# Hybrid gated-linear and latent attention block with MLP and gated projection

A Trainium2 kernel in Tile, and a series of changes to it. Each change is traced through the code, then its result is given.

Four 512-token blocks are normalized, transposed on TensorE and multiplied by `w_in`, whose weights are split into high and low float32r parts and combined by the three matmuls of `mm3`. The results feed gated linear attention pieces, which run over 256-token units with 128-token chunks, and `mla_tile`, which writes queries, keys and values to the DRAM tiles `qd`, `kd` and `vd`. The attention phase then walks 8 heads by 4 query blocks with a precomputed maximum as shift, while the remaining linear-attention pieces are drained between its steps. Two halves of 1024 tokens follow with output projection, squared-ReLU MLP and the gated projection of `p`. All tiles come from pools in SBUF, PSUM and DRAM, and Tile derives every wait between engines and DMAs from the tile accesses.

## The kernel

This version passes the check below.

~~~python
import math
from contextlib import ExitStack
import numpy as np
import concourse.bass as bass
import concourse.tile as tile
from concourse import mybir
from concourse.masks import make_identity
from concourse._compat import with_exitstack
F32 = mybir.dt.float32
F32R = mybir.dt.float32r
BF16 = mybir.dt.bfloat16
I32 = mybir.dt.int32
U8 = mybir.dt.uint8
AF = mybir.ActivationFunctionType
ALU = mybir.AluOpType
AX = mybir.AxisListType
PSUM = bass.MemoryType.PSUM
DRAM = bass.MemoryType.DRAM
P = 128
S = 2048
D = 1024
NT = S // P
BLK = 512
NB = S // BLK
FF = 4096
PLE = 256
EPS = 1e-6
GH, GK, GV = 4, 64, 128
RANK = 16
TAU = 16.0
MH, NOPE, ROPE, MV = 8, 64, 32, 64
QK = NOPE + ROPE
QR, KVR = 256, 128
THETA = 10000.0
O_GQ, O_GK, O_GV, O_LOW, O_GR, O_C = 0, 256, 512, 1024, 1040, 1552
CW = QR + KVR + ROPE
NEG = -1e30
WW = 320
VW = 2 * MV + 2
@with_exitstack
def hymba_block(ctx, tc, x, p, positions, attn_norm, w_in, gla_gate_w2, gla_gate_b,
                gla_out_norm, mla_q_norm, mla_w_uq, mla_kv_norm, mla_w_ukv, qk_norm_q,
                qk_norm_k, w_out, mlp_norm, w_mlp_up, w_mlp_down, ple_norm, w_ple_gate,
                b_ple_gate, w_ple_proj, out):
    nc = tc.nc
    V, A, G, T = nc.vector, nc.scalar, nc.gpsimd, nc.tensor
    dma = nc.sync.dma_start
    x, p, out = x[0], p[0, 0], out[0]
    w_in, w_uq, w_ukv, w_o = w_in[0], mla_w_uq[0], mla_w_ukv[0], w_out[0]
    w_up, w_down, w_gate, w_proj = w_mlp_up[0], w_mlp_down[0], w_ple_gate[0], w_ple_proj[0]
    const = ctx.enter_context(tc.tile_pool(name="const", bufs=1))
    small = ctx.enter_context(tc.tile_pool(name="small", bufs=4))
    dram = ctx.enter_context(tc.tile_pool(name="dram", bufs=1, space=DRAM))
    psG = ctx.enter_context(tc.tile_pool(name="psG", bufs=2, space=PSUM))
    def ps_big():
        return psG.tile([P, 2, 512], F32, name="big")
    def ps_gp():
        return psG.tile([P, 2, 512], F32, name="big")[:, 0]
    def ps_tp():
        return psG.tile([P, 512], F32, name="tp", bufs=2)
    def ps_mm():
        return psG.tile([P, 512], F32, name="mm", bufs=2)
    qd = dram.tile([MH, QK, 2, S], F32, name="qd")
    kd = dram.tile([MH, QK, 2, S], F32, name="kd")
    vd = dram.tile([MH, P, NT, VW], F32, name="vd")
    mixd = dram.tile([8, P, S], F32, name="mixd")
    ident = const.tile([P, P], F32, name="ident")
    make_identity(nc, ident)
    y0_b = const.tile([P, 1], F32, name="y0_b")
    V.memset(y0_b, 0.5 * math.log(2.0) * (127.0 - 0.0430))
    Y0_S = -0.5 * math.log(2.0) / float(1 << 23)
    def split(hi, lo, src, gain=None):
        if gain is None:
            A.copy(out=hi, in_=src)
            V.tensor_tensor(out=lo, in0=src, in1=hi, op=ALU.subtract)
        else:
            A.activation(hi, src, AF.Copy, scale=gain)
            V.scalar_tensor_tensor(out=lo, in0=src, scalar=gain, in1=hi, op0=ALU.mult, op1=ALU.subtract)
    def mm3(o, a, b, first, last):
        T.matmul(o, lhsT=a[0], rhs=b[0], start=first, stop=False)
        T.matmul(o, lhsT=a[0], rhs=b[1], start=False, stop=False)
        T.matmul(o, lhsT=a[1], rhs=b[0], start=False, stop=last)
    def rstd_of(ss, n, shape):
        v = small.tile(shape, F32, name="rs_v")
        V.tensor_scalar(out=v, in0=ss, scalar1=1.0 / n, scalar2=EPS, op0=ALU.mult, op1=ALU.add)
        y = small.tile(shape, F32, name="rs_y")
        A.activation(y, v.bitcast(I32), AF.Exp, bias=y0_b, scale=Y0_S)
        for _ in range(3):
            a = small.tile(shape, F32, name="rs_a")
            V.tensor_tensor(out=a, in0=y, in1=y, op=ALU.mult)
            V.scalar_tensor_tensor(out=a, in0=a, scalar=-0.5, in1=v, op0=ALU.mult, op1=ALU.mult)
            r = small.tile(shape, F32, name="rs_y")
            V.scalar_tensor_tensor(out=r, in0=a, scalar=1.5, in1=y, op0=ALU.add, op1=ALU.mult)
            y = r
        return y
    def norm_rows(work, xt, gain=None, inplace=False):
        sq = work.tile([P, D], BF16, name="nsq", bufs=1)
        ss = small.tile([P, 1], F32, name="nss")
        A.activation(sq, xt, AF.Square, accum_out=ss)
        r = rstd_of(ss, D, [P, 1])
        n = xt if inplace else work.tile([P, D], F32, name="nrm")
        if gain is None:
            V.tensor_scalar(out=n, in0=xt, scalar1=r, scalar2=None, op0=ALU.mult)
        else:
            V.scalar_tensor_tensor(out=n, in0=xt, scalar=r, in1=gain, op0=ALU.mult, op1=ALU.mult)
        return n
    def gain_cols(pool, name, vec, n):
        g = pool.tile([P, n], F32, name=name)
        for k in range(n):
            dma(out=g[:, k:k + 1], in_=vec[k * P:(k + 1) * P].unsqueeze(1))
        return g
    pgl = ExitStack()
    ca = pgl.enter_context(tc.tile_pool(name="ca", bufs=1))
    gin = pgl.enter_context(tc.tile_pool(name="gin", bufs=3))
    gw = pgl.enter_context(tc.tile_pool(name="gw", bufs=1))
    pge = ExitStack()
    def rpool(name, bufs, st):
        return st.enter_context(tc.tile_pool(name=name, bufs=bufs, side="right", reuse_waits="tile"))
    xp = rpool("xp", 2, pge)
    nTp = rpool("nTp", 1, pge)
    wp = rpool("wp", 9, pge)
    rawp = rpool("rawp", 3, pge)
    ml = rpool("ml", 2, pge)
    def wload(srcs, n):
        raws = []
        for k in range(n):
            raw = rawp.tile([P, WW], F32, name="raw")
            o = 0
            for (c0, n_) in srcs:
                dma(out=raw[:, o:o + n_], in_=w_in[k * P:(k + 1) * P, c0:c0 + n_])
                o += n_
            raws.append(raw)
        return raws
    def wtiles(srcs, ahead=()):
        res = []
        o = sum(n_ for _, n_ in srcs)
        for k in range(8):
            if k < len(ahead):
                raw = ahead[k]
            else:
                raw = rawp.tile([P, WW], F32, name="raw")
                o = 0
                for (c0, n_) in srcs:
                    dma(out=raw[:, o:o + n_], in_=w_in[k * P:(k + 1) * P, c0:c0 + n_])
                    o += n_
            w = wp.tile([P, 2, WW], F32R, name="w")
            split(w[:, 0, :o], w[:, 1, :o], raw[:, :o], gain_a[:, k:k + 1])
            res.append((w[:, 0, :o], w[:, 1, :o]))
        return res
    def tmp(shape, nm):
        return gw.tile(shape, F32, name=nm, tag="tmp", bufs=6)
    x_ahead = []
    def load_x(tt):
        xt = xp.tile([P, D], F32, name="xt")
        dma(out=xt, in_=x[tt * P:(tt + 1) * P, :])
        x_ahead.append(xt)
    load_x(0)
    rows = tmp([14, P], "rows")
    V.memset(rows, 1.0)
    dma(out=rows[0:8], in_=attn_norm[0].rearrange("(k p) -> k p", p=P))
    wx0 = wload([(O_C, QR), (O_LOW, RANK), (O_C + QR + KVR, ROPE)], 3)
    load_x(1)
    dma(out=rows[8:10], in_=mla_q_norm[0].rearrange("(k p) -> k p", p=P))
    dma(out=rows[10:11], in_=mla_kv_norm)
    dma(out=rows[11:12], in_=gla_out_norm)
    dma(out=rows[12:13, 0:NOPE], in_=qk_norm_q[:, 0:NOPE])
    dma(out=rows[13:14, 0:NOPE], in_=qk_norm_k[:, 0:NOPE])
    cols = ca.tile([P, 14], F32, name="cols")
    pp = ps_tp()
    T.transpose(pp[:, 0:14], rows, ident[:14, :14])
    V.tensor_copy(out=cols, in_=pp[:, 0:14])
    V.tensor_scalar(out=cols[:, 11:12], in0=cols[:, 11:12], scalar1=0.5, scalar2=None, op0=ALU.mult)
    V.tensor_scalar(out=cols[0:QK, 12:13], in0=cols[0:QK, 12:13], scalar1=1.0 / math.sqrt(QK), scalar2=None,
                    op0=ALU.mult)
    gain_a, gain_q, gain_kv, gn = cols[:, 0:8], cols[:, 8:10], cols[:, 10:11], cols[:, 11:12]
    gcol = [cols[0:QK, 12:13], cols[0:QK, 13:14]]
    w2 = ca.tile([RANK + 1, GH * GK], F32, name="w2")
    dma(out=w2[0:RANK], in_=gla_gate_w2[0])
    dma(out=w2[RANK:RANK + 1], in_=gla_gate_b)
    ones_col = ca.tile([P, 1], F32, name="ones_col")
    V.memset(ones_col, 1.0)
    tri = ca.tile([P, P], F32, name="tri")
    V.memset(tri, 1.0 / TAU)
    G.affine_select(out=tri, in_=tri, pattern=[[1, P]], compare_op=ALU.is_ge, fill=0.0,
                    base=0, channel_multiplier=-1)
    eye8 = ca.tile([P, P], U8, name="eye8")
    V.tensor_copy(out=eye8, in_=ident)
    LV = [64, 32, 16, 8, 4, 2, 1]
    NF = ROPE // 2
    cst = ca.tile([P, NT, 2, NF], F32, name="cst")
    rope_g = []
    for nm, src in (("q", qk_norm_q), ("k", qk_norm_k)):
        gb = ca.tile([P, ROPE], F32, name=f"gb{nm}")
        dma(out=gb, in_=src[0, NOPE:QK].partition_broadcast(P))
        rope_g.append(gb)
    pos_i = gw.tile([NT, P], I32, name="pos_i", tag="tmp", bufs=6)
    dma(out=pos_i, in_=positions[0].rearrange("(a b) -> a b", b=P))
    pos_f = tmp([NT, P], "pos_f")
    V.tensor_copy(out=pos_f, in_=pos_i)
    pp = ps_tp()
    T.transpose(pp[:, 0:NT], pos_f, ident[:NT, :NT])
    pos = tmp([P, NT], "pos")
    V.tensor_copy(out=pos, in_=pp[:, 0:NT])
    ang = tmp([P, NT, NF], "ang")
    for i in range(NF):
        f = float(np.float32(np.float64(THETA) ** (-(2.0 * i) / ROPE)))
        V.tensor_scalar(out=ang[:, :, i], in0=pos, scalar1=f, scalar2=None, op0=ALU.mult)
    MAGIC = 12582912.0
    TWO_PI = 2.0 * math.pi
    C1 = 6.28125
    C2 = float(np.float32(np.round((TWO_PI - C1) * 2 ** 21) / 2 ** 21))
    C3 = float(np.float32(TWO_PI - C1 - C2))
    LIM = 3.1415925
    k_t = tmp([P, NT, NF], "k_t")
    V.tensor_scalar(out=k_t, in0=ang, scalar1=1.0 / TWO_PI, scalar2=MAGIC, op0=ALU.mult, op1=ALU.add)
    V.tensor_scalar(out=k_t, in0=k_t, scalar1=MAGIC, scalar2=None, op0=ALU.subtract)
    red = tmp([P, NT, NF], "red")
    V.scalar_tensor_tensor(out=red, in0=k_t, scalar=-C1, in1=ang, op0=ALU.mult, op1=ALU.add)
    V.scalar_tensor_tensor(out=red, in0=k_t, scalar=-C2, in1=red, op0=ALU.mult, op1=ALU.add)
    V.scalar_tensor_tensor(out=red, in0=k_t, scalar=-C3, in1=red, op0=ALU.mult, op1=ALU.add)
    V.tensor_scalar(out=red, in0=red, scalar1=LIM, scalar2=-LIM, op0=ALU.min, op1=ALU.max)
    A.activation(cst[:, :, 1], red, AF.Sin)
    A.activation(red, red, AF.Abs)
    V.tensor_scalar(out=red, in0=red, scalar1=-1.0, scalar2=math.pi / 2, op0=ALU.mult, op1=ALU.add)
    A.activation(cst[:, :, 0], red, AF.Sin)
    masks = {}
    for h in LV:
        m = tmp([P, 64], f"mf{h}")
        V.memset(m, 1.0)
        mv = m.rearrange("p (a i) -> p a i", i=h)
        G.affine_select(out=mv, in_=mv, pattern=[[-2 * h, 64 // h], [0, h]],
                        compare_op=ALU.is_ge, fill=0.0, base=0, channel_multiplier=1)
        G.affine_select(out=mv, in_=mv, pattern=[[2 * h, 64 // h], [0, h]],
                        compare_op=ALU.is_ge, fill=0.0, base=h - 1, channel_multiplier=-1)
        mm = ca.tile([P, 64], U8, name=f"mk{h}")
        V.tensor_copy(out=mm, in_=m)
        masks[h] = mm
    st8, xq8, sz = [], [], []
    for lst, nm, w_ in ((st8, "st", P), (xq8, "xq", 64)):
        for i in range(2):
            t_ = ca.tile([P, 4, 2, w_], F32, name=f"{nm}{i}")
            G.memset(t_, 0.0)
            lst.append(t_)
    for i in range(2):
        t_ = ca.tile([P, 2, 2, GV], F32, name=f"sz{i}")
        G.memset(t_, 0.0)
        sz.append(t_)
    sz_n = [0]
    hones = ca.tile([P, 2], F32, name="hones")
    G.memset(hones, 0.0)
    for j in range(2):
        G.memset(hones[j * 64:(j + 1) * 64, j:j + 1], 1.0)
    xq_n = [0]
    def gla_pieces(u, tok0, gq, gk, gv, gs, bt):
        ctx_ = {}
        def setup():
            eb = gw.tile([P, 2, 2, P], F32, name="eb")
            A.activation(eb.rearrange("p g c t -> p (g c t)"), bt, AF.Exp)
            qe = gw.tile([P, 4, P], F32, name="qe")
            G.tensor_tensor(out=qe, in0=gq.rearrange("p g (c t) -> p (g c) t", t=P),
                            in1=eb.rearrange("p g c t -> p (g c) t"), op=ALU.mult)
            dk = tmp([P, 4, P], "dk")
            bc = bt.rearrange("p (a t) -> p a t", t=P)
            G.tensor_tensor(out=dk, in0=bc[:, :, P - 1:P].broadcast_to([P, 4, P]), in1=bc, op=ALU.subtract)
            A.activation(dk, dk, AF.Exp)
            G.tensor_tensor(out=dk, in0=gk.rearrange("p g (c t) -> p (g c) t", t=P), in1=dk, op=ALU.mult)
            ps = ps_tp().rearrange("p (a t) -> p a t", t=P)
            for a in range(4):
                T.transpose(ps[:, a], dk[:, a], ident)
            kdT = gw.tile([P, 2, 2, P], F32, name="kdT")
            A.copy(out=kdT.rearrange("p g c t -> p (g c) t"), in_=ps)
            ctx_.update(eb=eb, qe=qe, kdT=kdT, st=st8[u])
            st = st8[u]
            pr = tmp([P, 2, 256], "pr")
            G.tensor_tensor(out=pr, in0=gq, in1=gk, op=ALU.mult)
            ps = ps_gp()
            for a in range(4):
                T.matmul(ps[:, a * 2:a * 2 + 2], lhsT=pr.rearrange("p g (c t) -> p (g c) t", t=P)[:, a],
                         rhs=hones, start=True, stop=True)
            V.copy_predicated(st.rearrange("p a j t -> p (a j) t"), eye8.unsqueeze(1).broadcast_to([P, 8, P]),
                              ps[:, 0:8].unsqueeze(2).broadcast_to([P, 8, P]))
        def level(lv):
            st = ctx_["st"]
            na = 512 // (2 * lv)
            bv = bt.rearrange("p (a two i) -> p a two i", two=2, i=lv)
            dl = tmp([P, 512], "dl")
            dv = dl.rearrange("p (a two i) -> p a two i", two=2, i=lv)
            ref = bv[:, :, 0, lv - 1:lv].broadcast_to([P, na, lv])
            G.tensor_tensor(out=dv[:, :, 1], in0=bv[:, :, 1], in1=ref, op=ALU.subtract)
            G.tensor_tensor(out=dv[:, :, 0], in0=ref, in1=bv[:, :, 0], op=ALU.subtract)
            A.activation(dl, dl, AF.Exp)
            qv = gq.rearrange("p g (a two i) -> p (g a) two i", two=2, i=lv)
            kv_ = gk.rearrange("p g (a two i) -> p (g a) two i", two=2, i=lv)
            xq = xq8[xq_n[0] % 2]
            xq_n[0] += 1
            xv = xq.rearrange("p a j (b i) -> p a j b i", i=lv)
            n4 = na // 4
            for j in range(2):
                js = slice(j * 64, j * 64 + 64)
                V.tensor_tensor(out=xv[js, :, j], in0=qv[js, :, 1].rearrange("p (a b) i -> p a b i", b=n4),
                                in1=dv[js, :, 1].rearrange("p (a b) i -> p a b i", b=n4), op=ALU.mult)
            V.tensor_tensor(out=dv[:, :, 0], in0=kv_[:, :, 0], in1=dv[:, :, 0], op=ALU.mult)
            ps = ps_gp().rearrange("p (a n) -> p a n", n=P)
            for a in range(4):
                T.matmul(ps[:, a], lhsT=dl[:, a * P:(a + 1) * P], rhs=xq[:, a].rearrange("p j n -> p (j n)"),
                         start=True, stop=True)
            V.copy_predicated(
                st.rearrange("p a j (b two i) -> p (a j) b two i", two=2, i=lv)[:, :, :, 1],
                masks[lv].unsqueeze(1).broadcast_to([P, 8, 64]).rearrange("p c (b i) -> p c b i", i=lv),
                ps.rearrange("p a (j b i) -> p (a j) b i", j=2, i=lv))
        def chunk(c):
            st, qe, eb, kdT = ctx_["st"], ctx_["qe"], ctx_["eb"], ctx_["kdT"]
            state, new = sz[sz_n[0] % 2], sz[(sz_n[0] + 1) % 2]
            sz_n[0] += 1
            po = ps_gp().rearrange("p (g j t) -> p g j t", g=2, j=2)
            for g in range(2):
                for j in range(2):
                    h = g * 2 + j
                    T.matmul(po[:, g, j], lhsT=gv[:, c, h * GV:(h + 1) * GV],
                             rhs=st[:, g * 2 + c, j], start=True, stop=False)
                    T.matmul(po[:, g, j], lhsT=state[:, g, j], rhs=qe[:, g * 2 + c], start=False, stop=True)
            pk = ps_tp().rearrange("p (g v) -> p g v", v=GV)
            for h in range(GH):
                js = slice((h % 2) * 64, (h % 2) * 64 + 64)
                T.matmul(pk[js, h // 2], lhsT=kdT[:, h // 2, c, js], rhs=gv[:, c, h * GV:(h + 1) * GV],
                         start=True, stop=True)
            for g in range(2):
                for j in range(2):
                    js = slice(j * 64, j * 64 + 64)
                    V.scalar_tensor_tensor(out=new[js, g, j], in0=state[js, g, j], scalar=eb[js, g, c, P - 1:P],
                                           in1=pk[js, g], op0=ALU.mult, op1=ALU.add)
            os_ = tmp([P, GH, P], "os")
            po = po.rearrange("p g j t -> p (g j) t")
            A.activation(os_, po, AF.Square)
            o1 = tmp([P, GH, P], "o1")
            V.tensor_tensor(out=o1, in0=po, in1=gs[:, :, c * P:(c + 1) * P], op=ALU.mult)
            pm = ps_tp()
            for h in range(GH):
                T.matmul(pm[:, h:h + 1], lhsT=os_[:, h], rhs=ones_col, start=True, stop=True)
            r = rstd_of(pm[:, 0:GH], GV, [P, GH])
            pb = ps_tp().rearrange("p (a t) -> p a t", t=P)
            for h in range(GH):
                T.transpose(pb[:, h], r[:, h:h + 1].broadcast_to([P, P]), ident)
            of = tmp([P, GH, P], "of")
            V.scalar_tensor_tensor(out=of, in0=pb, scalar=gn, in1=o1, op0=ALU.mult, op1=ALU.mult)
            t0 = tok0 + c * P
            dma(out=mixd[0:GH, :, t0:t0 + P].rearrange("k p t -> p k t"), in_=of)
        return [setup] + [lambda l=l: level(l) for l in LV] + [lambda c=c: chunk(c) for c in range(2)]
    def mla_weights(c):
        wu = ml.tile([P, 2, 2, 384], F32R, name="wu", bufs=1)
        wk_ = ml.tile([P, 2, 512], F32R, name="wkv", bufs=1)
        for k in range(2):
            for o, n_ in ((0, 192), (192, 192)):
                raw = rawp.tile([P, WW], F32, name="raw")
                dma(out=raw[:, :n_], in_=w_uq[k * P:(k + 1) * P, c * 384 + o:c * 384 + o + n_])
                split(wu[:, 0, k, o:o + n_], wu[:, 1, k, o:o + n_], raw[:, :n_], gain_q[:, k:k + 1])
        for o in (0, 256):
            raw = rawp.tile([P, WW], F32, name="raw")
            dma(out=raw[:, :256], in_=w_ukv[:, c * 512 + o:c * 512 + o + 256])
            split(wk_[:, 0, o:o + 256], wk_[:, 1, o:o + 256], raw[:, :256], gain_kv)
        return wu, wk_
    def mla_tile(b, tt, c, wts, cT, krr, kss, rt, rc):
        wu, wk_ = wts
        gt = b * 4 + tt
        ts_ = slice(tt * P, (tt + 1) * P)
        h0 = c * 4
        qn = ml.tile([P, 4, QK], F32, name="qn")
        kn = ml.tile([P, 4, QK], F32, name="kn", bufs=1)
        ssq = ml.tile([P, 2, 4], F32, name="ssq")
        ps = ps_mm()
        for k in range(2):
            mm3(ps[:, :384], (cT[:, 0, k, ts_], cT[:, 1, k, ts_]), (wu[:, 0, k], wu[:, 1, k]), k == 0, k == 1)
        pv = ps[:, :384].rearrange("p (h d) -> p h d", d=QK)
        sq = ml.tile([P, 4, QK], F32, name="qsq")
        A.activation(sq, pv, AF.Square)
        A.copy(out=qn, in_=pv)
        V.tensor_reduce(out=ssq[:, 0], in_=sq, axis=AX.X, op=ALU.add)
        V.tensor_scalar(out=ssq[:, 0], in0=ssq[:, 0], scalar1=rc[:, 1, 0, tt:tt + 1], scalar2=None, op0=ALU.mult)
        qa = ml.tile([P, 4, ROPE], F32, name="qa", bufs=1)
        qb = ml.tile([P, 4, ROPE], F32, name="qb", bufs=1)
        qro = qn[:, :, NOPE:]
        G.tensor_tensor(out=qa, in0=qro, in1=rt[0][:, tt].unsqueeze(1).broadcast_to([P, 4, ROPE]), op=ALU.mult)
        G.tensor_tensor(out=qb, in0=qro, in1=rt[1][:, tt].unsqueeze(1).broadcast_to([P, 4, ROPE]), op=ALU.mult)
        G.tensor_tensor(out=qro[:, :, 0:16], in0=qa[:, :, 0:16], in1=qb[:, :, 16:32], op=ALU.subtract)
        G.tensor_tensor(out=qro[:, :, 16:32], in0=qa[:, :, 16:32], in1=qb[:, :, 0:16], op=ALU.add)
        vt = ml.tile([P, 4, VW], F32R, name="vt")
        V.memset(vt[:, :, MV:MV + 2].bitcast(F32), 1.0)
        ps = ps_mm()
        mm3(ps, (cT[:, 0, 2, ts_], cT[:, 1, 2, ts_]), (wk_[:, 0], wk_[:, 1]), True, True)
        pv = ps.rearrange("p (h d) -> p h d", d=NOPE + MV)
        sq = ml.tile([P, 4, QK], F32, name="qsq")
        A.activation(sq[:, :, 0:NOPE], pv[:, :, 0:NOPE], AF.Square)
        A.copy(out=kn[:, :, 0:NOPE], in_=pv[:, :, 0:NOPE])
        split(vt[:, :, 0:MV], vt[:, :, MV + 2:], pv[:, :, NOPE:], rc[:, 0, 1, tt:tt + 1])
        V.tensor_reduce(out=ssq[:, 1], in_=sq[:, :, 0:NOPE], axis=AX.X, op=ALU.add)
        dma(out=vd[h0:h0 + 4, :, gt].rearrange("h p d -> p h d"),
            in_=vt.bitcast(F32))
        V.tensor_scalar(out=ssq[:, 1], in0=ssq[:, 1], scalar1=rc[:, 1, 1, tt:tt + 1],
                        scalar2=kss[:, tt:tt + 1], op0=ALU.mult, op1=ALU.add)
        rs = rstd_of(ssq.rearrange("p a h -> p (a h)"), QK, [P, 8])
        rn = small.tile([P, 2, 4], F32, name="rn")
        V.tensor_tensor(out=rn, in0=rs.rearrange("p (a h) -> p a h", h=4),
                        in1=rc[:, 0, :, tt:tt + 1].broadcast_to([P, 2, 4]), op=ALU.mult)
        V.tensor_tensor(out=qn, in0=qn, in1=rn[:, 0].unsqueeze(2).broadcast_to([P, 4, QK]), op=ALU.mult)
        V.tensor_tensor(out=kn[:, :, 0:NOPE], in0=kn[:, :, 0:NOPE],
                        in1=rn[:, 1].unsqueeze(2).broadcast_to([P, 4, NOPE]), op=ALU.mult)
        V.tensor_tensor(out=kn[:, :, NOPE:], in0=rs[:, 4:8].unsqueeze(2).broadcast_to([P, 4, ROPE]),
                        in1=krr[:, tt].unsqueeze(1).broadcast_to([P, 4, ROPE]), op=ALU.mult)
        for src, dst, g in ((qn, qd, gcol[0]), (kn, kd, gcol[1])):
            tp = ps_tp().rearrange("p (a t) -> p a t", t=P)
            for hh in range(4):
                T.transpose(tp[:QK, hh], src[:, hh], ident)
            o = ml.tile([QK, 2, 4, P], F32R, name="qko")
            A.activation(o[:, 0], tp[:QK], AF.Copy, scale=g)
            V.scalar_tensor_tensor(out=o[:, 1], in0=tp[:QK], scalar=g, in1=o[:, 0],
                                   op0=ALU.mult, op1=ALU.subtract)
            for l in range(2):
                dma(out=dst[h0:h0 + 4, :, l, gt * P:(gt + 1) * P].rearrange("h p t -> p h t"),
                    in_=o[:, l].bitcast(F32))
    pend = []
    mla_q = []
    def drain(n=1):
        for _ in range(n):
            if pend:
                pend.pop(0)()
    def drain_mla(n=1):
        for _ in range(n):
            if mla_q:
                mla_q.pop(0)()
    for b in range(NB):
        nT = [nTp.tile([P, 2, 4, BLK], F32R, name=f"nT{i}") for i in range(2)]
        for tt in range(4):
            if not x_ahead:
                load_x(b * 4 + tt)
            xt = x_ahead.pop(0)
            n = norm_rows(xp, xt, inplace=True)
            for i in range(2):
                tp = ps_tp().rearrange("p (a t) -> p a t", t=P)
                for k in range(4):
                    kk = i * 4 + k
                    T.transpose(tp[:, k], n[:, kk * P:(kk + 1) * P], ident)
                ts_ = slice(tt * P, (tt + 1) * P)
                split(nT[i][:, 0, :, ts_], nT[i][:, 1, :, ts_], tp)
        def nst(k, ts_):
            t_ = nT[k // 4]
            return (t_[:, 0, k % 4, ts_], t_[:, 1, k % 4, ts_])
        rt = []
        bs_ = slice(b * 4, b * 4 + 4)
        for gi, gb in enumerate(rope_g):
            gbv = gb.rearrange("p (a i) -> p a i", a=2).unsqueeze(1).broadcast_to([P, 4, 2, NF])
            for ti in range(2):
                t_ = ml.tile([P, 4, 2, NF], F32, name=f"rt{gi}{ti}", bufs=1)
                G.tensor_tensor(out=t_, in0=cst[:, bs_, ti].unsqueeze(2).broadcast_to([P, 4, 2, NF]),
                                in1=gbv, op=ALU.mult)
                rt.append(t_.rearrange("p t a i -> p t (a i)"))
        wx = wtiles([(O_C, QR), (O_LOW, RANK), (O_C + QR + KVR, ROPE)], wx0 if b == 0 else ())
        XW = QR + RANK + ROPE
        cT = ml.tile([P, 2, 3, BLK], F32R, name="cT", bufs=1)
        lowT = gin.tile([RANK + 1, BLK], F32, name="lowT", bufs=1)
        krr = ml.tile([P, 4, ROPE], F32, name="krr")
        kss = ml.tile([P, 4], F32, name="kss")
        css = ml.tile([P, 2, 4], F32, name="css")
        for tt in range(4):
            ts_ = slice(tt * P, (tt + 1) * P)
            ps = ps_mm()
            for k in range(8):
                mm3(ps[:, :XW], nst(k, ts_), wx[k], k == 0, k == 7)
            c = ml.tile([P, XW + 1], F32, name="c")
            A.copy(out=c[:, 0:QR + RANK], in_=ps[:, 0:QR + RANK])
            G.memset(c[:, QR + RANK:QR + RANK + 1], 1.0)
            kr = c[:, QR + RANK + 1:]
            A.copy(out=kr, in_=ps[:, QR + RANK:XW])
            sq = ml.tile([P, QR], BF16, name="csq", bufs=1)
            A.activation(sq, c[:, 0:QR], AF.Square, accum_out=css[:, 0, tt:tt + 1])
            A.activation(sq[:, 0:ROPE], kr, AF.Square, accum_out=kss[:, tt:tt + 1])
            ra = small.tile([P, ROPE], F32, name="kra")
            rb = small.tile([P, ROPE], F32, name="krb")
            G.tensor_tensor(out=ra, in0=kr, in1=rt[2][:, tt], op=ALU.mult)
            G.tensor_tensor(out=rb, in0=kr, in1=rt[3][:, tt], op=ALU.mult)
            G.tensor_tensor(out=krr[:, tt, 0:16], in0=ra[:, 0:16], in1=rb[:, 16:32], op=ALU.subtract)
            G.tensor_tensor(out=krr[:, tt, 16:32], in0=ra[:, 16:32], in1=rb[:, 0:16], op=ALU.add)
            tp = ps_tp().rearrange("p (a t) -> p a t", t=P)
            for k in range(2):
                T.transpose(tp[:, k], c[:, k * P:(k + 1) * P], ident)
            T.transpose(tp[:RANK + 1, 2], c[:, QR:QR + RANK + 1], ident)
            split(cT[:, 0, 0:2, ts_], cT[:, 1, 0:2, ts_], tp[:, 0:2])
            V.tensor_copy(out=lowT[:, ts_], in_=tp[:RANK + 1, 2])
            drain(2)
        bts = []
        for u in range(2):
            ps = ps_gp()
            for c in range(2):
                T.matmul(ps[:, c * 256:(c + 1) * 256], lhsT=lowT[:, (u * 2 + c) * P:(u * 2 + c + 1) * P],
                         rhs=w2, start=True, stop=True)
            la = tmp([P, 512], "la")
            A.activation(la, ps, AF.Abs)
            A.activation(la, la, AF.Exp, scale=-1.0)
            A.activation(la, la, AF.Ln, bias=ones_col)
            V.scalar_tensor_tensor(out=la, in0=ps, scalar=0.0, in1=la, op0=ALU.min, op1=ALU.subtract)
            la = la.rearrange("p (c f) -> p c f", c=2)
            ps = ps_tp().rearrange("p (g c t) -> p g c t", g=2, c=2)
            for c in range(2):
                for g in range(2):
                    T.matmul(ps[:, g, c], lhsT=la[:, c, g * P:(g + 1) * P], rhs=tri, start=True, stop=True)
            bt = gin.tile([P, 512], F32, name="bt")
            A.copy(out=bt, in_=ps.rearrange("p g c t -> p (g c t)"))
            bts.append(bt)
        gvs = []
        wy = wtiles([(O_C + QR, KVR), (O_GV, 192)])
        for tt in range(4):
            if tt % 2 == 0:
                gvs.append(gin.tile([P, 2, GH * GV], F32, name="gv"))
            ts_ = slice(tt * P, (tt + 1) * P)
            ps = ps_mm()
            for k in range(8):
                mm3(ps[:, :320], nst(k, ts_), wy[k], k == 0, k == 7)
            c = ml.tile([P, KVR], F32, name="ckv")
            A.copy(out=c, in_=ps[:, 0:KVR])
            A.copy(out=gvs[tt // 2][:, tt % 2, 0:192], in_=ps[:, KVR:320])
            sq = ml.tile([P, QR], BF16, name="csq", bufs=1)
            A.activation(sq[:, 0:KVR], c, AF.Square, accum_out=css[:, 1, tt:tt + 1])
            tp = ps_tp().rearrange("p (a t) -> p a t", t=P)
            T.transpose(tp[:, 0], c, ident)
            split(cT[:, 0, 2, ts_], cT[:, 1, 2, ts_], tp[:, 0])
            drain()
        rc = ml.tile([P, 2, 2, 4], F32, name="rc")
        V.tensor_scalar(out=css[:, 1], in0=css[:, 1], scalar1=QR / KVR, scalar2=None, op0=ALU.mult)
        r = rstd_of(css.rearrange("p a t -> p (a t)"), QR, [P, 8])
        V.tensor_copy(out=rc[:, 0].rearrange("p a t -> p (a t)"), in_=r)
        V.tensor_tensor(out=rc[:, 1].rearrange("p a t -> p (a t)"), in0=r, in1=r, op=ALU.mult)
        for c in range(2):
            box = {}
            mla_q.append(lambda c=c, box=box: box.update(w=mla_weights(c)))
            for tt in range(4):
                mla_q.append(lambda b=b, tt=tt, c=c, box=box, a=(cT, krr, kss, rt, rc): mla_tile(b, tt, c, box["w"], *a))
        wz = wtiles([(O_GV + 192, 320)])
        for tt in range(4):
            ts_ = slice(tt * P, (tt + 1) * P)
            ps = ps_mm()
            for k in range(8):
                mm3(ps[:, :320], nst(k, ts_), wz[k], k == 0, k == 7)
            A.copy(out=gvs[tt // 2][:, tt % 2, 192:512], in_=ps[:, :320])
            drain()
            drain_mla()
        gss = [gin.tile([P, GH, 256], F32, name="gs") for _ in range(2)]
        for j in range(4):
            if j % 2 == 0:
                wr = wtiles([(O_GR + j * P, 256)])
            ps = ps_mm()
            js = slice((j % 2) * P, (j % 2 + 1) * P)
            for k in range(8):
                mm3(ps, (wr[k][0][:, js], wr[k][1][:, js]), nst(k, slice(0, BLK)), k == 0, k == 7)
            e = tmp([P, BLK], "sil")
            A.activation(e, ps, AF.Tanh, scale=0.5)
            for u in range(2):
                us = slice(u * 256, (u + 1) * 256)
                V.scalar_tensor_tensor(out=gss[u][:, j], in0=e[:, us], scalar=1.0, in1=ps[:, us],
                                       op0=ALU.add, op1=ALU.mult)
            drain(2)
            drain_mla()
        gqk = []
        for c0, nm, sc in ((O_GQ, "gq", GK ** -0.5), (O_GK, "gk", 1.0)):
            pair = [gin.tile([P, 2, 256], F32, name=nm) for _ in range(2)]
            wg = wtiles([(c0, 256)])
            for j in range(2):
                ps = ps_mm()
                js = slice(j * P, (j + 1) * P)
                for k in range(8):
                    mm3(ps, (wg[k][0][:, js], wg[k][1][:, js]), nst(k, slice(0, BLK)), k == 0, k == 7)
                for u in range(2):
                    A.mul(out=pair[u][:, j], in_=ps[:, u * 256:(u + 1) * 256], mul=sc)
                drain(2)
                drain_mla()
            gqk.append(pair)
        drain(len(pend))
        for u in range(2):
            pend += gla_pieces(u, b * BLK + u * 256, gqk[0][u], gqk[1][u], gvs[u], gss[u], bts[u])
    drain_mla(len(mla_q))
    pge.close()
    pat = ExitStack()
    ah = rpool("ah", 2, pat)
    aw = rpool("aw", 2, pat)
    def load_head(h):
        kT = ah.tile([QK + 1, 2, S], F32R, name="kT")
        vv = ah.tile([P, NT, VW], F32R, name="vv")
        for l in range(2):
            dma(out=kT[0:QK, l].bitcast(F32), in_=kd[h, :, l])
        G.memset(kT[QK:QK + 1, 0].bitcast(F32), 1.0)
        dma(out=vv.bitcast(F32), in_=vd[h])
        return kT, vv
    def shift_pieces(h, jb, kT):
        qT = ah.tile([QK + 1, 2, BLK], F32R, name="qT", bufs=4)
        for l in range(2):
            dma(out=qT[0:QK, l].bitcast(F32), in_=qd[h, :, l, jb * BLK:(jb + 1) * BLK])
        nm = aw.tile([P, 4], F32, name="nm", bufs=4)
        seq = []
        for s_ in range(4):
            n = (jb * 4 + s_ + 1) * P
            ns = -(-n // 512)
            ws = [n // P // ns + (1 if a < n // P % ns else 0) for a in range(ns)]
            mx = aw.tile([P, 4], F32, name="mx", bufs=4) if ns > 1 else None
            def strip(s_, a, c0, w_, ns, mx):
                ps = ps_tp()
                T.matmul(ps[:, :w_], lhsT=qT[0:QK, 0, s_ * P:(s_ + 1) * P], rhs=kT[0:QK, 0, c0:c0 + w_],
                         start=True, stop=True)
                if a == ns - 1:
                    V.memset(ps[0:64, w_ - 64:w_], NEG)
                if ns == 1:
                    V.tensor_reduce(out=nm[:, s_:s_ + 1], in_=ps[:, :w_], axis=AX.X, op=ALU.max, negate=True)
                else:
                    V.tensor_reduce(out=mx[:, a:a + 1], in_=ps[:, :w_], axis=AX.X, op=ALU.max)
                    if a == ns - 1:
                        V.tensor_reduce(out=nm[:, s_:s_ + 1], in_=mx[:, :ns], axis=AX.X, op=ALU.max, negate=True)
            c0 = 0
            for a, w_ in enumerate(ws):
                seq.append(lambda s_=s_, a=a, c0=c0, w_=w_ * P, ns=ns, mx=mx: strip(s_, a, c0, w_, ns, mx))
                c0 += w_ * P
        def row():
            ps = ps_tp()
            for s_ in range(4):
                T.transpose(ps[0:1, s_ * P:(s_ + 1) * P], nm[:, s_:s_ + 1], ident)
            A.copy(out=qT[QK:QK + 1, 0], in_=ps[0:1])
        seq.append(row)
        return qT, seq
    def attend(h, jb, kT, vv, qT):
        npair = 2 * jb + 2
        box, phs = {}, {}
        def sc(pr_):
            ps = ps_big()
            cols = []
            for e in range(2):
                kb = pr_ * 2 + e
                c0 = max(0, kb - 4 * jb) * P
                ks = slice(kb * P, (kb + 1) * P)
                o = ps[:, e, c0:]
                T.matmul(o, lhsT=kT[:, 0, ks], rhs=qT[:, 0, c0:], start=True, stop=False)
                T.matmul(o, lhsT=kT[0:QK, 0, ks], rhs=qT[0:QK, 1, c0:], start=False, stop=False)
                T.matmul(o, lhsT=kT[0:QK, 1, ks], rhs=qT[0:QK, 0, c0:], start=False, stop=True)
                cols.append(c0)
            pe = aw.tile([P, 2, 512], F32, name="pe", bufs=3)
            ph = aw.tile([P, 2, 2, 512], F32R, name="ph", bufs=3)
            if cols[1] == 0:
                A.activation(pe, ps, AF.Exp)
                split(ph[:, 0], ph[:, 1], pe)
            else:
                for e in range(2):
                    c0 = cols[e]
                    V.memset(ps[64:, e, c0:c0 + 64], NEG)
                    A.activation(pe[:, e, c0:], ps[:, e, c0:], AF.Exp)
                    split(ph[:, 0, e, c0:], ph[:, 1, e, c0:], pe[:, e, c0:])
            phs[pr_] = (ph, cols)
        def pv(pr_):
            if pr_ == 0:
                box["po"] = ps_mm()
            po, (ph, cols) = box["po"], phs.pop(pr_)
            for e in range(2):
                kb, c0 = pr_ * 2 + e, cols[e]
                lastk = kb == 4 * jb + 3
                ops = [(slice(0, MV + 2), 0), (slice(MV + 2, VW), 0), (slice(0, MV + 2), 1)]
                for n_, (vs, l) in enumerate(ops):
                    T.matmul(po[0:vs.stop - vs.start, c0:], lhsT=vv[:, kb, vs], rhs=ph[:, l, e, c0:],
                             start=(kb == 0 and n_ == 0), stop=(lastk and n_ == 2))
        def fin():
            po = box["po"]
            lr = aw.tile([1, 512], F32, name="lr")
            A.copy(out=lr, in_=po[MV:MV + 1])
            ps = ps_tp()
            for s_ in range(4):
                T.transpose(ps[:, s_:s_ + 1], lr[:, s_ * P:(s_ + 1) * P], ident[0:1, 0:1])
            rl = aw.tile([P, 4], F32, name="rl")
            V.reciprocal(out=rl, in_=ps[:, 0:4])
            pb = ps_tp()
            for s_ in range(4):
                T.transpose(pb[0:MV, s_ * P:(s_ + 1) * P], rl[:, s_:s_ + 1].broadcast_to([P, MV]), ident)
            rb = aw.tile([MV, 512], F32, name="rb")
            A.copy(out=rb, in_=pb[0:MV])
            om = aw.tile([MV, 512], F32, name="om")
            V.tensor_tensor(out=om, in0=po[0:MV], in1=rb, op=ALU.mult)
            r0 = (h % 2) * 64
            dma(out=mixd[4 + h // 2, r0:r0 + 64, jb * BLK:(jb + 1) * BLK], in_=om)
        return [(lambda r=r: sc(r), lambda r=r: pv(r)) for r in range(npair)], fin
    LOOK = 2
    AHEAD = 2
    steps = [(h, jb) for h in range(MH) for jb in range(4)]
    heads, qTs, shifts = {}, {}, []
    state_n = [0]
    def open_step():
        n_ = state_n[0]
        if n_ < len(steps):
            h, jb = steps[n_]
            if h not in heads:
                heads[h] = load_head(h)
            qTs[n_], seq = shift_pieces(h, jb, heads[h][0])
            shifts.extend((n_, f) for f in seq)
            state_n[0] += 1
    open_step()
    flow, fins = [], {}
    for n_, (h, jb) in enumerate(steps):
        npair = 2 * jb + 2
        for r in range(npair):
            flow.append((n_, r, r == npair - 1))
    built = {}
    def pieces(n_):
        if n_ not in built:
            while state_n[0] <= n_:
                open_step()
            while shifts and shifts[0][0] <= n_:
                shifts.pop(0)[1]()
            h, jb = steps[n_]
            built[n_] = attend(h, jb, *heads[h], qTs[n_])
        return built[n_]
    done_sc = 0
    for i, (n_, r, last) in enumerate(flow):
        while done_sc < min(i + 1 + LOOK, len(flow)):
            m_, r_, _ = flow[done_sc]
            pieces(m_)[0][r_][0]()
            done_sc += 1
        for _ in range(3):
            if not shifts:
                if state_n[0] <= n_ + AHEAD:
                    open_step()
            if shifts and shifts[0][0] <= n_ + AHEAD:
                shifts.pop(0)[1]()
        drain()
        pieces(n_)[0][r][1]()
        if last:
            pieces(n_)[1]()
            built[n_] = None
        if pgl is not None and not pend:
            pgl.close()
            pgl = None
            pcl = ctx.enter_context(ExitStack())
            cc = pcl.enter_context(tc.tile_pool(name="cc", bufs=1, reuse_waits="tile"))
            rw = pcl.enter_context(tc.tile_pool(name="rw", bufs=4, reuse_waits="tile"))
            wr_ = pcl.enter_context(tc.tile_pool(name="wr", bufs=12, reuse_waits="tile"))
    pat.close()
    pcr = ctx.enter_context(ExitStack())
    gain_m = cc.tile([P, D], F32, name="gain_m")
    dma(out=gain_m, in_=mlp_norm[0].partition_broadcast(P))
    gain_p = gain_cols(cc, "gain_p", ple_norm[0], 8)
    bias_p = cc.tile([P, D], F32, name="bias_p")
    dma(out=bias_p, in_=b_ple_gate[0].partition_broadcast(P))
    xTp = rpool("xTp", 2, pcr)
    hp = rpool("hp", 8, pcr)
    ap_ = rpool("ap", 5, pcr)
    wk = rpool("wk", 1, pcr)
    def wtile2(src, shape=None, gain=None):
        raw = rw.tile([P, 512], F32, name="raw2")
        if shape:
            dma(out=raw.rearrange("p (k f) -> p k f", k=shape), in_=src)
        else:
            dma(out=raw, in_=src)
        t_ = wr_.tile([P, 2, 512], F32R, name="w2_")
        split(t_[:, 0], t_[:, 1], raw, gain)
        return t_.rearrange("p l (k f) -> p l k f", k=shape) if shape else t_
    def rows_T(ht, gain, dst, ts_):
        n = norm_rows(wk, ht, gain)
        for i in range(2):
            tp = ps_tp().rearrange("p (a t) -> p a t", t=P)
            for k in range(4):
                kk = i * 4 + k
                T.transpose(tp[:, k], n[:, kk * P:(kk + 1) * P], ident)
            split(dst[:, 0, i * 4:i * 4 + 4, ts_], dst[:, 1, i * 4:i * 4 + 4, ts_], tp)
    for H in range(2):
        t0 = H * 1024
        mix = []
        for c in range(2):
            m = xTp.tile([P, 2, 8, BLK], F32R, name="xT")
            for k in range(8):
                raw = rw.tile([P, 512], F32, name="raw2")
                dma(out=raw, in_=mixd[k, :, t0 + c * BLK:t0 + (c + 1) * BLK])
                split(m[:, 0, k], m[:, 1, k], raw)
            mix.append(m)
        hts = []
        for tt in range(8):
            ht = hp.tile([P, D], F32, name="h")
            dma(out=ht, in_=x[t0 + tt * P:t0 + (tt + 1) * P, :])
            hts.append(ht)
        for nh in range(2):
            ns = slice(nh * 512, (nh + 1) * 512)
            w = [wtile2(w_o[k * P:(k + 1) * P, ns]) for k in range(8)]
            for tt in range(8):
                ts_ = slice((tt % 4) * P, (tt % 4 + 1) * P)
                ps = ps_mm()
                m = mix[tt // 4]
                for k in range(8):
                    mm3(ps, (m[:, 0, k, ts_], m[:, 1, k, ts_]), (w[k][:, 0], w[k][:, 1]), k == 0, k == 7)
                V.tensor_tensor(out=hts[tt][:, ns], in0=ps, in1=hts[tt][:, ns], op=ALU.add)
        mT = [xTp.tile([P, 2, 8, BLK], F32R, name="xT") for _ in range(2)]
        for tt in range(8):
            rows_T(hts[tt], gain_m, mT[tt // 4], slice((tt % 4) * P, (tt % 4 + 1) * P))
        for fg in range(FF // 256):
            f0 = fg * 256
            wu = [wtile2(w_up[kp * 256:(kp + 1) * 256, f0:f0 + 256].rearrange("(k p) f -> p k f", p=P), 2)
                  for kp in range(4)]
            wd = [[wtile2(w_down[f0 + f * P:f0 + (f + 1) * P, nh * 512:(nh + 1) * 512]) for nh in range(2)]
                  for f in range(2)]
            at = {}
            for f in range(2):
                fs = slice(f * P, (f + 1) * P)
                for c in range(2):
                    ps = ps_mm()
                    for k in range(8):
                        wt = wu[k // 2]
                        mm3(ps, (wt[:, 0, k % 2, fs], wt[:, 1, k % 2, fs]), (mT[c][:, 0, k], mT[c][:, 1, k]),
                            k == 0, k == 7)
                    r = wk.tile([P, 512], F32, name="rl_", bufs=2)
                    A.activation(r, ps, AF.Relu)
                    V.tensor_tensor(out=r, in0=ps, in1=r, op=ALU.mult)
                    a = ap_.tile([P, 2, 512], F32R, name="a")
                    split(a[:, 0], a[:, 1], r)
                    at[f, c] = a
            for tt in range(8):
                ts_ = slice((tt % 4) * P, (tt % 4 + 1) * P)
                ps = ps_big()
                for nh in range(2):
                    for f in range(2):
                        a = at[f, tt // 4]
                        mm3(ps[:, nh], (a[:, 0, ts_], a[:, 1, ts_]), (wd[f][nh][:, 0], wd[f][nh][:, 1]), f == 0, f == 1)
                hv = hts[tt].rearrange("p (a n) -> p a n", a=2)
                V.tensor_tensor(out=hv, in0=ps, in1=hv, op=ALU.add)
        rT = [xTp.tile([P, 2, 8, BLK], F32R, name="xT") for _ in range(2)]
        pT = [ap_.tile([P, 2, 512], F32R, name="a").rearrange("p l (k t) -> p l k t", k=2) for _ in range(4)]
        for tt in range(8):
            pr = wk.tile([P, PLE], F32, name="prow", bufs=2)
            dma(out=pr, in_=p[t0 + tt * P:t0 + (tt + 1) * P, :])
            tp = ps_tp().rearrange("p (a t) -> p a t", t=P)
            for k in range(2):
                T.transpose(tp[:, k], pr[:, k * P:(k + 1) * P], ident)
            ts_ = slice((tt % 2) * P, (tt % 2 + 1) * P)
            split(pT[tt // 2][:, 0, :, ts_], pT[tt // 2][:, 1, :, ts_], tp[:, 0:2])
        for tt in range(8):
            rows_T(hts[tt], None, rT[tt // 4], slice((tt % 4) * P, (tt % 4 + 1) * P))
        for nh in range(2):
            ns = slice(nh * 512, (nh + 1) * 512)
            w = [wtile2(w_gate[k * P:(k + 1) * P, ns], gain=gain_p[:, k:k + 1]) for k in range(8)]
            wj = [wtile2(w_proj[k * P:(k + 1) * P, ns]) for k in range(2)]
            for tt in range(8):
                ts_ = slice((tt % 4) * P, (tt % 4 + 1) * P)
                ps = ps_big()
                r_ = rT[tt // 4]
                for k in range(8):
                    mm3(ps[:, 0], (r_[:, 0, k, ts_], r_[:, 1, k, ts_]), (w[k][:, 0], w[k][:, 1]), k == 0, k == 7)
                tg = slice((tt % 2) * P, (tt % 2 + 1) * P)
                pq = pT[tt // 2]
                for k in range(2):
                    mm3(ps[:, 1], (pq[:, 0, k, tg], pq[:, 1, k, tg]), (wj[k][:, 0], wj[k][:, 1]), k == 0, k == 1)
                sg = wk.tile([P, 512], F32, name="sg", bufs=2)
                V.tensor_tensor(out=sg, in0=ps[:, 0], in1=bias_p[:, ns], op=ALU.add)
                A.activation(sg, sg, AF.Tanh, scale=0.5)
                V.scalar_tensor_tensor(out=sg, in0=sg, scalar=1.0, in1=ps[:, 1], op0=ALU.add, op1=ALU.mult)
                hs = hts[tt][:, ns]
                V.scalar_tensor_tensor(out=hs, in0=sg, scalar=0.5, in1=hs, op0=ALU.mult, op1=ALU.add)
                dma(out=out[t0 + tt * P:t0 + (tt + 1) * P, ns], in_=hs)
_INS = ['x', 'p', 'positions', 'attn_norm', 'w_in', 'gla_gate_w2', 'gla_gate_b', 'gla_out_norm',
        'mla_q_norm', 'mla_w_uq', 'mla_kv_norm', 'mla_w_ukv', 'qk_norm_q', 'qk_norm_k', 'w_out',
        'mlp_norm', 'w_mlp_up', 'w_mlp_down', 'ple_norm', 'w_ple_gate', 'b_ple_gate', 'w_ple_proj']
_OUTS = [((1, S, D), 'float32')]
def kernel(**inputs):
    import numpy as _np
    import concourse.bacc as _bacc
    import concourse.tile as _tile
    from concourse import mybir as _mybir
    from concourse.bass_utils import run_bass_kernel_spmd as _run
    nc = _bacc.Bacc("TRN2", target_bir_lowering=False, num_devices=1)
    arrays, args = {}, []
    for name in _INS:
        a = _np.ascontiguousarray(inputs[name])
        arrays[f"in_{name}_dram"] = a
        args.append(nc.dram_tensor(f"in_{name}_dram", a.shape, _mybir.dt.from_np(a.dtype), kind="ExternalInput").ap())
    for i, (shape, dtype) in enumerate(_OUTS):
        dt = _mybir.dt.from_np(_np.dtype(dtype))
        args.append(nc.dram_tensor(f"out_{i}_dram", shape, dt, kind="ExternalOutput").ap())
    with _tile.TileContext(nc) as tc:
        hymba_block(tc, *args)
    r = _run(nc, [arrays], core_ids=[0])
    got = tuple(r.results[0][f"out_{i}_dram"] for i in range(len(_OUTS)))
    return got[0]
~~~

## The check

Each version is built for the chip and then run in the instruction-level simulator with its race detector on. The run must end, and the outputs must be finite and agree with the reference within bounds. A version can fail by a data race (a PSUM bank conflict among them), a semaphore race, a deadlock, NaN or inf, wrong values, a read of memory that it has not written, or a refusal by the build. The simulator fills memory that was never written with NaN and refuses most reads of bytes that still belong to an earlier tile. Tile gives a tile its slot at its first write; tiles of one tag take their slots in the order in which the code first writes them, while other ready work may be reordered; a deadlock over slots is found when the kernel is built.

## Change 1, to the kernel above

~~~diff
--- before.py
+++ after.py
@@ -388,24 +388,27 @@
         ps = ps_mm()
         mm3(ps, (cT[:, 0, 2, ts_], cT[:, 1, 2, ts_]), (wk_[:, 0], wk_[:, 1]), True, True)
         pv = ps.rearrange("p (h d) -> p h d", d=NOPE + MV)
+        V.tensor_copy(out=kn[:, :, 0:NOPE], in_=pv[:, :, 0:NOPE])
         sq = ml.tile([P, 4, QK], F32, name="qsq")
         A.activation(sq[:, :, 0:NOPE], pv[:, :, 0:NOPE], AF.Square)
-        A.copy(out=kn[:, :, 0:NOPE], in_=pv[:, :, 0:NOPE])
-        split(vt[:, :, 0:MV], vt[:, :, MV + 2:], pv[:, :, NOPE:], rc[:, 0, 1, tt:tt + 1])
         V.tensor_reduce(out=ssq[:, 1], in_=sq[:, :, 0:NOPE], axis=AX.X, op=ALU.add)
+        split(vt[:, :, 0:MV], vt[:, :, MV + 2:], pv[:, :, NOPE:])
         dma(out=vd[h0:h0 + 4, :, gt].rearrange("h p d -> p h d"),
             in_=vt.bitcast(F32))
-        V.tensor_scalar(out=ssq[:, 1], in0=ssq[:, 1], scalar1=rc[:, 1, 1, tt:tt + 1],
-                        scalar2=kss[:, tt:tt + 1], op0=ALU.mult, op1=ALU.add)
+        V.tensor_scalar(out=ssq[:, 1], in0=ssq[:, 1], scalar1=kss[:, tt:tt + 1], scalar2=None, op0=ALU.add)
         rs = rstd_of(ssq.rearrange("p a h -> p (a h)"), QK, [P, 8])
-        rn = small.tile([P, 2, 4], F32, name="rn")
-        V.tensor_tensor(out=rn, in0=rs.rearrange("p (a h) -> p a h", h=4),
-                        in1=rc[:, 0, :, tt:tt + 1].broadcast_to([P, 2, 4]), op=ALU.mult)
-        V.tensor_tensor(out=qn, in0=qn, in1=rn[:, 0].unsqueeze(2).broadcast_to([P, 4, QK]), op=ALU.mult)
+        V.tensor_tensor(out=qn, in0=qn, in1=rs[:, 0:4].unsqueeze(2).broadcast_to([P, 4, QK]), op=ALU.mult)
         V.tensor_tensor(out=kn[:, :, 0:NOPE], in0=kn[:, :, 0:NOPE],
-                        in1=rn[:, 1].unsqueeze(2).broadcast_to([P, 4, NOPE]), op=ALU.mult)
+                        in1=rs[:, 4:8].unsqueeze(2).broadcast_to([P, 4, NOPE]), op=ALU.mult)
         V.tensor_tensor(out=kn[:, :, NOPE:], in0=rs[:, 4:8].unsqueeze(2).broadcast_to([P, 4, ROPE]),
                         in1=krr[:, tt].unsqueeze(1).broadcast_to([P, 4, ROPE]), op=ALU.mult)
+        qa = ml.tile([P, 4, ROPE], F32, name="qa", bufs=1)
+        qb = ml.tile([P, 4, ROPE], F32, name="qb", bufs=1)
+        qro = qn[:, :, NOPE:]
+        V.tensor_tensor(out=qa, in0=qro, in1=rt[0][:, tt].unsqueeze(1).broadcast_to([P, 4, ROPE]), op=ALU.mult)
+        V.tensor_tensor(out=qb, in0=qro, in1=rt[1][:, tt].unsqueeze(1).broadcast_to([P, 4, ROPE]), op=ALU.mult)
+        V.tensor_tensor(out=qro[:, :, 0:16], in0=qa[:, :, 0:16], in1=qb[:, :, 16:32], op=ALU.subtract)
+        V.tensor_tensor(out=qro[:, :, 16:32], in0=qa[:, :, 16:32], in1=qb[:, :, 0:16], op=ALU.add)
         for src, dst, g in ((qn, qd, gcol[0]), (kn, kd, gcol[1])):
             tp = ps_tp().rearrange("p (a t) -> p a t", t=P)
             for hh in range(4):
@@ -430,9 +433,9 @@
     for b in range(NB):
         nT = [nTp.tile([P, 2, 4, BLK], F32R, name=f"nT{i}") for i in range(2)]
         for tt in range(4):
-            if not x_ahead:
-                load_x(b * 4 + tt)
-            xt = x_ahead.pop(0)
+            r0 = (b * 4 + tt) * P
+            xt = xp.tile([P, D], F32, name="xt")
+            dma(out=xt, in_=x[r0:r0 + P, :])
             n = norm_rows(xp, xt, inplace=True)
             for i in range(2):
                 tp = ps_tp().rearrange("p (a t) -> p a t", t=P)
~~~

In `mla_tile` the change removes the `rc` factors from `v`, the key statistic and `rn`, copies `kn` on the vector engine, adds a rotary block after normalization, and loads `xt` directly instead of through `x_ahead`. Two things are to be checked: whether the columns `qn[:, :, NOPE:]` are rotated exactly once, and whether the latent scale held in `rc` reaches `qn`, `kn` and `vt` exactly once.

The four GpSimd operations that fill `qa` and `qb` and rewrite `qro[:, :, 0:16]` and `qro[:, :, 16:32]` stand above the edited lines and remain. They rotate `qn[:, :, NOPE:]` before the `v` projection. The added vector block reads the rotated columns and applies `rt[0]` and `rt[1]` again. The query columns are turned by twice the position's angle, with the gain inside `rt` applied twice, while `krr` is turned once.

`cT` is split from `c`, a plain copy of the projection, so its latents are unnormalized. `rc[:, 0]` holds the missing factor and `rc[:, 1]` its square. `ssq[:, 0]` is still multiplied by `rc[:, 1, 0, tt:tt + 1]`, yet `qn` receives only `rs[:, 0:4]`: the factor reaches it zero times. `ssq[:, 1]` adds unscaled squares to `kss`, so `rs[:, 4:8]` is wrong for both parts of `kn`. `vt` is split with no gain, and nothing later rescales it.

The tiles of `load_x(0)` and `load_x(1)` merely go unread; `xt` gets the same rows. Every access stays ordered, so finite but wrong numbers reach `qd`, `kd` and `vd`.

Verdict: it gives wrong values.

Result: the version gave wrong values.

~~~text
output 0 (1, 2048, 1024): relative error 1.098e+00 (under 2e-2 is asked for); farthest at (0, 2016, 336): 7.338125705718994 for -13.703771591186523
~~~

## Change 2, to the kernel above

~~~diff
--- before.py
+++ after.py
@@ -232,8 +232,8 @@
                         compare_op=ALU.is_ge, fill=0.0, base=0, channel_multiplier=1)
         G.affine_select(out=mv, in_=mv, pattern=[[2 * h, 64 // h], [0, h]],
                         compare_op=ALU.is_ge, fill=0.0, base=h - 1, channel_multiplier=-1)
-        mm = ca.tile([P, 64], U8, name=f"mk{h}")
-        V.tensor_copy(out=mm, in_=m)
+        mm = ca.tile([P, 8, 64], U8, name=f"mk{h}")
+        V.tensor_copy(out=mm, in_=m.unsqueeze(1).broadcast_to([P, 8, 64]))
         masks[h] = mm
     st8, xq8, sz = [], [], []
     for lst, nm, w_ in ((st8, "st", P), (xq8, "xq", 64)):
@@ -305,9 +305,9 @@
                 T.matmul(ps[:, a], lhsT=dl[:, a * P:(a + 1) * P], rhs=xq[:, a].rearrange("p j n -> p (j n)"),
                          start=True, stop=True)
             V.copy_predicated(
-                st.rearrange("p a j (b two i) -> p (a j) b two i", two=2, i=lv)[:, :, :, 1],
-                masks[lv].unsqueeze(1).broadcast_to([P, 8, 64]).rearrange("p c (b i) -> p c b i", i=lv),
-                ps.rearrange("p a (j b i) -> p (a j) b i", j=2, i=lv))
+                st.rearrange("p a j (b two i) -> p (a j b) two i", two=2, i=lv)[:, :, 1],
+                masks[lv].rearrange("p c (b i) -> p (c b) i", i=lv),
+                ps.rearrange("p a (b i) -> p (a b) i", i=lv))
         def chunk(c):
             st, qe, eb, kdT = ctx_["st"], ctx_["qe"], ctx_["eb"], ctx_["kdT"]
             state, new = sz[sz_n[0] % 2], sz[(sz_n[0] + 1) % 2]
~~~

The change stores each level mask as a full `[P, 8, 64]` tile and regroups the three operands of the level's `V.copy_predicated` so that the outer dimensions merge into one. Two things are to be checked: whether the merged views of `st`, `masks[lv]` and `ps` walk corresponding elements in the same order at every `lv`, and whether the larger `mk` tiles in `ca` fit in SBUF beside the other open pools.

`st` is `[P, 4, 2, 128]`, and 128 splits into 64/`lv` groups of `2 * lv`. Strides 256, 128 and `2 * lv` merge, since 64/`lv` groups of `2 * lv` are exactly 128; `[:, :, 1]` leaves 512/`lv` rows of `lv`. In `mk`, `c` has stride 64 and `b` stride `lv`, again 512/`lv` rows. In `ps` the 128 columns of each `a` are `j` times 64 plus `b` times `lv` plus `i`, so `(a b)` with 128/`lv` groups runs through `a`, `j`, group in that order. All three walk the same sequence, from 8 rows at `lv` 64 to 512 rows at `lv` 1. Every `c` of the mask holds the same `m`.

Seven masks grow from 64 to 512 bytes, so `ca` takes 24,064 bytes per partition. Padded to 32 bytes, `const` and `small` take 2,208, `gin` 45,056, `gw` 18,432, `xp` 10,240, `nTp` 32,768, `wp` 23,040, `rawp` 3,840 and `ml` 51,008: 210,656 together. The Trainium skill's SBUF page leaves about 208 KiB. With `ah` and `aw` instead, the sum is 205,024.

Verdict: it passes the check.

Result: the version passed the check.

## Change 3, on top of change 2

~~~diff
--- before.py
+++ after.py
@@ -170,7 +170,7 @@
     T.transpose(pp[:, 0:14], rows, ident[:14, :14])
     V.tensor_copy(out=cols, in_=pp[:, 0:14])
     V.tensor_scalar(out=cols[:, 11:12], in0=cols[:, 11:12], scalar1=0.5, scalar2=None, op0=ALU.mult)
-    V.tensor_scalar(out=cols[0:QK, 12:13], in0=cols[0:QK, 12:13], scalar1=1.0 / math.sqrt(QK), scalar2=None,
+    V.tensor_scalar(out=cols[0:NOPE, 12:13], in0=cols[0:NOPE, 12:13], scalar1=1.0 / math.sqrt(QK), scalar2=None,
                     op0=ALU.mult)
     gain_a, gain_q, gain_kv, gn = cols[:, 0:8], cols[:, 8:10], cols[:, 10:11], cols[:, 11:12]
     gcol = [cols[0:QK, 12:13], cols[0:QK, 13:14]]
~~~

The change limits the multiplication of column 12 of `cols` by `1.0 / math.sqrt(QK)` to the first `NOPE` partitions instead of the first `QK`. Two things are to be checked: whether partitions `NOPE:QK` of `gcol[0]` hold written, finite values when `mla_tile` uses them as a scale, and whether the rotary rows stored in `qd` carry the factor `1.0 / math.sqrt(QK)` exactly once.

`V.memset(rows, 1.0)` fills all 14 rows of 128 columns, and row 12 receives `qk_norm_q` only in columns `0:NOPE`. After the transpose and `V.tensor_copy(out=cols, in_=pp[:, 0:14])`, column 12 holds the gain on partitions 0 to 63 and 1.0 on partitions 64 to 127. Partitions 64 to 95 of `gcol[0]` are thus written and finite; the narrowed multiplication simply leaves them at 1.0.

In `mla_tile` the transposed query has its rotary columns on partitions 64 to 95, and both parts of `o` are formed with `g` as the per-partition scale. That scale is the only place where 1/sqrt(96) enters. `rt` is the product of `cst` and the rotary gain, `rs` and `rc` are norms, and the `AF.Exp` over the scores has no scale.

The content rows carry the factor once and the rotary rows zero times, so the latter enter `qd` sqrt(96), about 9.8, times too large. Every score adds a correct content term to an enlarged rotary term. The maximum in `nm` comes from the same `qT`, so the exponentials stay finite while the attention weights are wrong.

Verdict: it gives wrong values.

Result: the version gave wrong values.

~~~text
output 0 (1, 2048, 1024): relative error 1.094e+00 (under 2e-2 is asked for); farthest at (0, 744, 795): -14.237309455871582 for 8.084486961364746
~~~

## Change 4, to the kernel above

~~~diff
--- before.py
+++ after.py
@@ -87,7 +87,7 @@
         A.activation(y, v.bitcast(I32), AF.Exp, bias=y0_b, scale=Y0_S)
         for _ in range(3):
             a = small.tile(shape, F32, name="rs_a")
-            V.tensor_tensor(out=a, in0=y, in1=y, op=ALU.mult)
+            G.tensor_tensor(out=a, in0=y, in1=y, op=ALU.mult)
             V.scalar_tensor_tensor(out=a, in0=a, scalar=-0.5, in1=v, op0=ALU.mult, op1=ALU.mult)
             r = small.tile(shape, F32, name="rs_y")
             V.scalar_tensor_tensor(out=r, in0=a, scalar=1.5, in1=y, op0=ALU.add, op1=ALU.mult)
~~~

The change moves the squaring of `y` inside the Newton loop of `rstd_of` from the vector engine to GpSimd. Two things are to be checked: whether `y` and `a` lie in SBUF at every call of `rstd_of`, including the one that passes `pm`, and whether the reads and writes of the rotating `rs_a` and `rs_y` slots stay ordered across the engines that now share them.

`small` is opened without a `space` argument, so `rs_v`, `rs_y` and `rs_a` are SBUF tiles at every call. In `chunk`, `pm[:, 0:GH]` enters as `ss` and is read only by `V.tensor_scalar(out=v, in0=ss, ...)`, still on the vector engine. The moved line reads `y` and writes `a`; `y` is the output of `A.activation` or the previous `r`. GpSimd therefore touches no PSUM, which the Trainium skill's PSUM page forbids it.

Each call writes four `rs_y` tiles and three `rs_a` tiles, against four slots per tag. Within a pass, GpSimd writes `a`, the vector engine rewrites `a` in place and then reads `a` and `y` to make `r`; the next square reads that `r`. Each step consumes the tile of the step before, and Tile waits on exactly these accesses across engines.

A reused slot waits for its readers, now including the GpSimd square. The returned `y` is consumed by code standing before the next `rstd_of` call in every caller, so no slot waits on later work. The product remains an elementwise float32 one.

Verdict: it passes the check.

Result: the version passed the check.

## Change 5, to the kernel above

~~~diff
--- before.py
+++ after.py
@@ -471,8 +471,11 @@
             kr = c[:, QR + RANK + 1:]
             A.copy(out=kr, in_=ps[:, QR + RANK:XW])
             sq = ml.tile([P, QR], BF16, name="csq", bufs=1)
-            A.activation(sq, c[:, 0:QR], AF.Square, accum_out=css[:, 0, tt:tt + 1])
+            ss = small.tile([P, 1], F32, name="css")
+            A.activation(sq, c[:, 0:QR], AF.Square, accum_out=ss)
             A.activation(sq[:, 0:ROPE], kr, AF.Square, accum_out=kss[:, tt:tt + 1])
+            r = rstd_of(ss, QR, [P, 1])
+            V.tensor_scalar(out=c[:, 0:QR], in0=c[:, 0:QR], scalar1=r, scalar2=None, op0=ALU.mult)
             ra = small.tile([P, ROPE], F32, name="kra")
             rb = small.tile([P, ROPE], F32, name="krb")
             G.tensor_tensor(out=ra, in0=kr, in1=rt[2][:, tt], op=ALU.mult)
@@ -515,10 +518,12 @@
             for k in range(8):
                 mm3(ps[:, :320], nst(k, ts_), wy[k], k == 0, k == 7)
             c = ml.tile([P, KVR], F32, name="ckv")
-            A.copy(out=c, in_=ps[:, 0:KVR])
             A.copy(out=gvs[tt // 2][:, tt % 2, 0:192], in_=ps[:, KVR:320])
             sq = ml.tile([P, QR], BF16, name="csq", bufs=1)
-            A.activation(sq[:, 0:KVR], c, AF.Square, accum_out=css[:, 1, tt:tt + 1])
+            ss = small.tile([P, 1], F32, name="css")
+            A.activation(sq[:, 0:KVR], ps[:, 0:KVR], AF.Square, accum_out=ss)
+            r = rstd_of(ss, KVR, [P, 1])
+            V.tensor_scalar(out=c, in0=ps[:, 0:KVR], scalar1=r, scalar2=None, op0=ALU.mult)
             tp = ps_tp().rearrange("p (a t) -> p a t", t=P)
             T.transpose(tp[:, 0], c, ident)
             split(cT[:, 0, 2, ts_], cT[:, 1, 2, ts_], tp[:, 0])
~~~

The change normalizes each latent tile `c` by its own `rstd_of` result before transposing, and sends the sums of squares to a new `small` tile instead of the `ml` tile `css`. Two things are to be checked: whether every element of the `ml` tile `css` is written before the code building `rc` reads it, and whether `rc` applies no second normalization to the latents in `cT`.

The `ml` tile `css = ml.tile([P, 2, 4], F32, name="css")` had two kinds of writer: `accum_out=css[:, 0, tt:tt + 1]` in the `wx` loop and `accum_out=css[:, 1, tt:tt + 1]` in the `wy` loop. Both now send their sums to `ss`, a separate `[P, 1]` tile of `small` that happens to bear the same name. Zero of the eight columns of the `ml` tile are written. After the `wy` loop of block 0, `V.tensor_scalar(out=css[:, 1], in0=css[:, 1], scalar1=QR / KVR, ...)` reads four columns that nothing has filled. The run breaks at this read; `css[:, 0]` would be read equally unwritten by the following `rstd_of`.

`cT` now receives latents already multiplied by their own `r`, while `mla_tile` still multiplies by `rc` in `rn`, in `ssq` and in the split into `vt`. That is a second fault, a further scale on normalized data. It is met later, because `rc` is computed from `css` and `mla_tile` needs `rc`.

Verdict: it reads memory that it has not written, or goes out of bounds.

Result: the version read memory that it had not written, or went out of bounds.

~~~text
RuntimeError: Attempt to read data for sbuf tensor css_451 (id: 114) accessed memory that's uninitialized
~~~

## Change 6, to the kernel above

~~~diff
--- before.py
+++ after.py
@@ -232,8 +232,8 @@
                         compare_op=ALU.is_ge, fill=0.0, base=0, channel_multiplier=1)
         G.affine_select(out=mv, in_=mv, pattern=[[2 * h, 64 // h], [0, h]],
                         compare_op=ALU.is_ge, fill=0.0, base=h - 1, channel_multiplier=-1)
-        mm = ca.tile([P, 64], U8, name=f"mk{h}")
-        V.tensor_copy(out=mm, in_=m)
+        mm = ca.tile([P, 8, 64], U8, name=f"mk{h}")
+        V.tensor_copy(out=mm, in_=m.unsqueeze(1).broadcast_to([P, 8, 64]))
         masks[h] = mm
     st8, xq8, sz = [], [], []
     for lst, nm, w_ in ((st8, "st", P), (xq8, "xq", 64)):
@@ -306,7 +306,7 @@
                          start=True, stop=True)
             V.copy_predicated(
                 st.rearrange("p a j (b two i) -> p (a j) b two i", two=2, i=lv)[:, :, :, 1],
-                masks[lv].unsqueeze(1).broadcast_to([P, 8, 64]).rearrange("p c (b i) -> p c b i", i=lv),
+                masks[lv].rearrange("p c (b i) -> p c b i", i=lv),
                 ps.rearrange("p a (j b i) -> p (a j) b i", j=2, i=lv))
         def chunk(c):
             st, qe, eb, kdT = ctx_["st"], ctx_["qe"], ctx_["eb"], ctx_["kdT"]
~~~

The change stores each level mask as a full `[P, 8, 64]` tile, written from a broadcast of `m`, and passes it to `V.copy_predicated` without the broadcast at use. Two things are to be checked: whether the mask view, the strided `st` view and the `ps` view agree in shape and element order at every `lv`, and whether the larger `mk` tiles in `ca` fit in SBUF beside the other open pools.

`masks[lv]` is now `[P, 8, 64]`, and `"p c (b i) -> p c b i"` with `i=lv` gives `[P, 8, 64/lv, lv]`. The `st` view merges `a` and `j` into 8, splits 128 into 64/`lv` groups of two halves of `lv`, and takes half 1: the same shape. The `ps` view splits each 128 columns into `j` of 64 and then 64/`lv` groups of `lv`, again `[P, 8, 64/lv, lv]` with `a` outside `j`. At `lv` 64 this is 8 by 1 by 64, at `lv` 1 it is 8 by 64 by 1. The copy from `m.unsqueeze(1).broadcast_to([P, 8, 64])` puts the same 64 values in each of the eight rows, so each predicate equals `m` at its group and offset.

Seven tiles of 512 bytes replace seven of 64, adding 3,136 bytes and bringing `ca` to 24,064 per partition. With `const` and `small` (2,208), `gin` (45,056), `gw` (18,432), `xp` (10,240), `nTp` (32,768), `wp` (23,040), `rawp` (3,840) and `ml` (51,008) the total is 210,656, below the about 208 KiB of the Trainium skill's SBUF page. The attention phase needs 205,024.

Verdict: it passes the check.

Result: the version passed the check.
